# A change to a kernel

A Trainium2 kernel in raw Bass. Each change is traced through the code before it is run; then its result is given, and at the end why.

## The inputs

From the reference program:

~~~python
D_MODEL = 1024
BATCH = 1
SEQ = 512
DEPTH = 2
N_MIXERS = 2
EPS = 1e-6
NEG_INF = -1e30
HG_HEADS = 8
HG_DK = 128
HG_DV = D_MODEL // HG_HEADS
HG_CHUNK = 64
NSA_HEADS = 16
NSA_KV = 4
NSA_GROUP = NSA_HEADS // NSA_KV
NSA_HD = D_MODEL // NSA_HEADS
CMP_LEN = 32
CMP_STRIDE = 16
SEL_LEN = 64
SEL_TOPK = 16
WINDOW = 512
Q_BLOCK = 32
FORCED_SCORE = 1e4
D_FF = 2816
CONV_W = 3
DEPTH_2 = 1
D_MIX = D_MODEL
ATT_WIDTH = D_MIX // 2
POOL_WIDTH = D_MIX - ATT_WIDTH
HEAD_DIM = 64
N_HEADS = ATT_WIDTH // HEAD_DIM
IDX_HEADS = 4
IDX_DIM = 64
IDX_ROPE_DIM = 32
INDEX_TOPK = 256
POOL_WINDOWS = (2, 4, 8, 16)
N_POOL_GROUPS = len(POOL_WINDOWS)
POOL_CH = POOL_WIDTH // N_POOL_GROUPS
ROPE_THETA = 10000.0
NORM_EPS = 1e-6
Q_BLOCK_2 = 128
IN_SPLITS = (ATT_WIDTH, ATT_WIDTH, ATT_WIDTH, IDX_HEADS * IDX_DIM, IDX_DIM, IDX_HEADS, POOL_WIDTH)
IN_COLS = sum(IN_SPLITS)
_drawn_inputs = setup_inputs
def setup_inputs(seed=0):
    out = dict(first_inputs(seed))
    for name, value in second_inputs(seed + 1).items():
        if name != "x":
            out[name + "_2"] = value
    return out
def setup_inputs(seed=0):
    import zlib
    import numpy as np
    out = dict(_drawn_inputs(seed))
    spreads = {}
    factors = {'norm_mix': 4.153,
     'norm_ffn': 4.608,
     'hg_gnorm': 6.855,
     'nsa_cmp_pe': 4.018,
     'ffn_conv_b': 6.146,
     'ffn1_norm_2': 4.722,
     'mix_norm_2': 4.058,
     'q_norm_2': 8.0,
     'k_norm_2': 8.0,
     'ffn2_norm_2': 7.487,
     'pool_scale_2': 2.713}
    for name, (base, spread) in spreads.items():
        noise = np.random.default_rng([zlib.crc32(name.encode()), seed]).standard_normal(out[name].shape)
        drawn = base * np.exp(spread * noise) if base else spread * noise
        out[name] = __import__('jax').numpy.asarray(drawn.astype(out[name].dtype))
    for name, factor in factors.items():
        out[name] = (out[name] * factor).astype(out[name].dtype)
    return out
~~~

## The kernel

This version passes the check below. Parts that the changes do not touch are left out, as marked.

~~~python
import numpy as np
import concourse.bass as bass
import concourse.mybir as mybir
F32 = mybir.dt.float32
F32R = mybir.dt.float32r
I32 = mybir.dt.int32
ALU = mybir.AluOpType
ACT = mybir.ActivationFunctionType
AX = mybir.AxisListType
P = 128
S = 512
D = 1024
# ... lines 13 to 28 left out
    cols, at = [], {}
    def put(name, a):
        a = np.asarray(a, np.float32).reshape(P, -1)
        at[name] = (sum(c.shape[1] for c in cols), a.shape[1])
# ... lines 33 to 69 left out
    def at(self, key):
        if not self.table:
            return self.sem, 1
        return self.sem, self.table[self.name, key]
# ... lines 74 to 76 left out
    def wait_ge(self, sem, value):
        if self.passed.get(sem.name, 0) < value:
            self.e.wait_ge(sem, value)
            self.passed[sem.name] = value
# ... lines 81 to 88 left out
w_low mod_unit_added mod_ready small_vec vec_copied x_new scaled h_low dve_evac hg_placed hg_query hg_state head_scaled
# ... lines 90 to 101 left out
class Kernel:
# ... lines 103 to 131 left out
    def memory(self):
# ... lines 133 to 167 left out
        at = ar + 81920 + 5 * 512
# ... lines 169 to 185 left out
        at = [self.m_at]
# ... lines 187 to 230 left out
        place = {n: ar + 45056 + 8192 * j for j, n in enumerate(("t1", "t2", "t3", "t4"))}
        self.feat = {n: sb(f"feat_{n}", [P, 4, 2, 256], F32R, at=at) for n, at in place.items()}
        self.feat_raw = {n: sb(f"feat_raw_{n}", [P, 4, 2, 256], at=at) for n, at in place.items()}
        self.ring_hi = [sb(f"ring_hi{j}", [P, 2, S], F32R, at=place[n]) for j, n in enumerate(("t1", "t3"))]
        self.ring_lo = [sb(f"ring_lo{j}", [P, 2, S], F32R, at=place[n] + 4096) for j, n in enumerate(("t1", "t3"))]
# ... lines 236 to 265 left out
        io, at, used = self.io, {}, [0] * 4
# ... lines 267 to 283 left out
    def plan(self):
        io, self.unit = self.io, {}
        self.units, self.loads, self.load_at, self.slot, self.slot_before, self.raw_before = [], [], {}, [], [], []
        raw_held, split_held, turn = {}, {}, {"raw": 0, "split": 0}
        self.blocks = {}
        self.mod_b = self.v["ada_b"].rearrange("p (l a k) -> p l a k", l=2, a=6)
        def load(key, pieces, slot=None):
            if slot is None:
                slot, turn["raw"] = turn["raw"], (turn["raw"] + 1) % RAW
# ... lines 293 to 296 left out
        def unit(width, fast=None, slots=SPL):
# ... lines 298 to 318 left out
        def ffn(tag, gate_w, up_w, down_w):
            for g in range(PLAIN_GROUPS if tag in FAST else UP_GROUPS):
                pieces = both(gate_w, up_w, 2 * g)
                group((tag, g), lambda u, pieces=pieces: pieces(pairs_of(tag)[u]))
            if tag in FAST:
                for g in range(PLAIN_GROUPS, UP_GROUPS):
                    for name, w, k in (("a11", gate_w, 0), ("a12", gate_w, 1), ("a21", up_w, 0), ("a22", up_w, 1)):
                        self.blocks[tag, g, name] = w[512 * k:512 * k + 512, 256 * g:256 * g + 256].rearrange("(kk p) c -> p kk c", p=P)
                    for name in ("a11", "third", "a12", "a22", "chain"):
# ... lines 328 to 338 left out
        for kt in range(KD):
# ... lines 340 to 369 left out
            return self.loads[self.load_at[u]][1]
        return fast_slot(fast[1], WEIGHTS_IN.get(fast[2], PRODUCTS[fast[2]][0]))
    def raw(self, u):
        return self.w_raw[self.raw_slot(u)]
    def hi(self, u):
        return self.w_hi[self.slot[u]]
    def lo(self, u):
        return self.w_lo[self.slot[u]]
    def moving(self, feature, kt):
        if feature.startswith("t"):
            return self.feat[feature][:, kt, 0, :], self.feat[feature][:, kt, 1, :]
        kt, tok = kt + 4 * (feature[1] == "2"), slice(256 * (feature[2] == "2"), 256 * (feature[2] == "2") + 256)
        return self.h_hi[:, kt, tok], self.h_lo[:, kt, tok]
    def cb_of(self, tag, j):
        return self.gate_buf[:, j, :] if tag in FAST else self.cb[j][:, :]
    def half(self, t, width):
        if width > 512:
            return t[:, 0:width]
        return t[:, :].rearrange("p (a b) -> p a b", a=2)[:, :, 0:width]
MODS_HG, MODS_A = 40, 72
MODS_BESIDE_Q = 16
def mod_signal(m):
    return m % 4 if m < MODS_BESIDE_Q or MODS_HG <= m < MODS_A else m % 2
def mod_buffer(K, m):
    if m >= MODS_A:
        return K.m_acc[:, 2 + m % 2, :]
    if m < MODS_BESIDE_Q:
        return (K.m_raw[0][:, :], K.m_raw[1][:, :], K.m_acc[:, 2, :], K.m_acc[:, 3, :])[m % 4]
    return (K.m_raw[0][:, :], K.m_raw[1][:, :], K.m_acc[:, 4, :], K.w_raw[RAW][:, :])[mod_signal(m)]
def mods_beside(tag, n):
    if tag == "ffn_a":
        turn = n - 1 - (n > UP_GROUPS)
        return range(MODS_HG + 2 * turn, MODS_HG + 2 * turn + 2) if n != UP_GROUPS and 0 <= turn < (MODS_A - MODS_HG) // 2 else ()
    return range(MODS_A + n, MODS_A + n + 1) if tag == "ffn_b" and n < KD else ()
MOD_BESIDE = [(0, 2, 0), (0, 3, 1), (0, 4, 2), (0, 5, 3), (1, 0, 0), (1, 1, 0), (1, 2, 1), (1, 3, 2), (1, 4, 3), (1, 5, 4)]
POOL_SQUARES = ("hg", "ffn_a", "nsa")
HALVES = (1, 0)
PLAIN = {"ffn_b": "ffn_c", "ffn_c": "dsa_in", "dsa": "ffn_d"}
# ... lines 408 to 414 stand in the diff
            "p2": ("a12", "b21", "X"), "p4": ("a22", "t4", "Z"), "p3": ("s4", "b22", "Y")}
OPENING = ("p5", "p1", "p7", "p6")
WEIGHTS_IN = {"p5": "chain", "p6": "chain", "p3": "chain", "p7": "third"}
OPENS_WITH = {"chain": "a21", "third": "a11"}
LAST_READ = {"chain": "p3", "third": "p7", "a11": "p1", "a12": "p2", "a22": "p4"}
ADDED = {"p6": "a11", "p3": "a12"}
# ... lines 421 to 427 stand in the diff
    return up_banks(tag, g)["XYZW".index(role)]
def halves_of(tag):
    return (0, 1) if tag in ("ffn_c", "ffn_d") else HALVES
def pairs_of(h_tag):
    return (2, 3, 0, 1) if h_tag in ("ffn_c", "ffn_d") else (0, 1, 2, 3)
def up_banks(tag, g):
    first = 4 * ((g + (tag in ("ffn_c", "ffn_d"))) % 2)
    return range(first, first + 4)
OUT_PAIRS = {"hg": (0, 1, 2, 3), "nsa": (0, 1, 2, 3), "dsa": (2, 3, 0, 1)}
DSA_GROUPS = (("index", 1536, 324), ("k", 512, 512), ("q", 0, 512), ("u", 1860, 512), ("v", 1024, 512))
INDEX, KEYS, QUERIES, POOLED, VALUES = range(5)
DSA_LOW_BY_POOL = (7, 8, 9, 14, 18, 19)
TOP_K_ROUNDS = {5: 2, 6: 2, 7: 1, 8: 3, 9: 3, 10: 3, 11: 3, 12: 2, 13: 1, 14: 3, 15: 3, 16: 4, 17: 3}
def w_low(K, u):
    return K["w_low_pool" if u - K.unit["dsa", 0] in DSA_LOW_BY_POOL else "w_low"].at(u)
def norm_order(tag):
    return [4 * half + n for half in halves_of(tag) for n in range(4)]
def norm_bank(tag):
    return 4
def raw_free(K, e, key, before):
    if type(key) is tuple and key[1] == PLAIN_GROUPS:
        e.wait_ge(*K["unit_multiplied"].at(K.unit[key[0], 0] - 1))
    if type(before) is tuple:
        tag, g, name = before
        e.wait_ge(*K["w_low"].at(K.unit[tag, g, LAST_READ[name]]))
        for product, added in ADDED.items():
            if added == name:
                e.wait_ge(*K["pool_sum"].at((tag, g, PRODUCTS[product][0])))
    elif before is not None:
        e.wait_ge(*w_low(K, before))
def sync_program(K):
    nc, sp = K.nc, K.sp
    def weights(n):
        key, slot, pieces = K.loads[n]
        raw_free(K, sp, key, K.raw_before[n])
        for kk, cols, src in pieces:
            if kk is None:
                to = K.w_raw[slot][:, cols]
# ... lines 466 to 563 left out
    at = FIRST_SUMS_AT + KD * part + j
# ... lines 565 to 574 left out
def tensor_hgrn_first(K):
    pe, mm, u0 = K.pe, K.nc.tensor.matmul, K.unit["hg", "f"]
    for kt in range(KD):
# ... lines 578 to 581 left out
        if last:
            pe.wait_ge(*w_low(K, u))
# ... lines 584 to 590 left out
        else:
# ... lines 592 to 605 left out
            pe.wait_ge(*w_low(K, u))
# ... lines 607 to 613 left out
    for n in range(FIRST_TILES, KD):
        u = u0 + KD + n - FIRST_TILES
        hi, lo = K.hi(u), K.lo(u)
        pe.wait_ge(*w_low(K, u))
        for kt in range(KD):
# ... lines 619 to 650 left out
    for kt in norm_order(tag)[first:]:
# ... lines 652 to 662 left out
def tensor_unit_products(K, tag, u, items, done=None, midway=None):
    n = 0
    for at, (out, lhsT, rhs, start, stop) in enumerate(items):
# ... lines 666 to 678 left out
def feature_items(K, u, banks, moving=None, count=KD, by_bank=False, first=0):
# ... lines 680 to 684 left out
        kt, c, out = 2 * u[1] + kk, kk * 512 + n * P, K.ps[:, banks[n], :]
# ... lines 686 to 688 left out
def token_items(K, u, banks, width, by_bank=False, features=None, count=KD):
# ... lines 690 to 694 left out
        kt, w = 2 * u[1] + kk, slice(kk * 512, kk * 512 + width)
# ... lines 696 to 699 left out
def hid_items(K, u, n, banks, by_token, by_bank=False):
# ... lines 701 to 714 left out
def tensor_first_unit(K, h_tag, u0, banks, width=None):
    hi, lo = K.hi(u0), K.lo(u0)
    K.pe.wait_ge(*K["w_low"].at(u0))
    for kt in range(2):
# ... lines 719 to 734 left out
def tensor_group(K, h_tag, u0, banks, width=None, beside=None, tag=None, midway=None, first=False):
    pairs = pairs_of(h_tag)
    for u in range(4):
# ... lines 738 to 743 left out
        K.pe.wait_ge(*w_low(K, u0 + u))
        at = (u0 + u, pairs[u])
# ... lines 746 to 766 left out
def tensor_hgrn_beside(K, i):
    pe, (n, gi, u) = K.pe, beside_levels(i)
    at, banks, before = K.unit["hg", n, gi] + u, range(4, 8), beside_levels(i - 1) if i else ("q", 1, 3)
    pe.wait_ge(*K["w_low"].at(at))
    items = token_items(K, (at, u), banks, 512, by_bank=u == 3) if n == "v" else feature_items(K, (at, u), banks, by_bank=u == 3)
    for index, (out, lhsT, rhs, start, stop) in enumerate(items):
        if u == 0 and index < 12 and index % 3 == 0:
            evac_wait(K, pe, ("hg", before[0], 4 * before[1] + index // 3))
        ins = K.nc.tensor.matmul(out, lhsT, rhs, start=start, stop=stop)
        if u == 3 and index % 6 == 5 and index < 23:
            ins.then_inc(*K["feature_sum"].up((("hg_in", n, gi), index // 6)))
# ... lines 778 to 877 left out
        for after, fn in ((2, turn), (3, carry), (5, square_sum), (4, output)):
# ... lines 879 to 891 left out
    tile, at = K.decay_at[m] if m else (K.proj[:, 8:16, :].rearrange("p h t -> p (h t)"), 0)
# ... lines 893 to 906 left out
def tensor_out_unit(K, tag, i, u):
    gi, pair = HALVES[i], OUT_PAIRS[tag][u]
    at = K.unit[tag + "_out", gi] + u
    K.pe.wait_ge(*K["h_low"].at((tag + "_out", 2 * pair + 1)))
    K.pe.wait_ge(*w_low(K, at))
# ... lines 912 to 915 left out
def tensor_ffn(K, tag):
    pe = K.pe
    before = PLAIN_BEFORE.get(tag)
# ... lines 919 to 921 left out
    def emptied(g):
        if tag in FAST and g >= PLAIN_GROUPS:
# ... lines 924 to 930 left out
    for g in range(PLAIN_GROUPS if tag in FAST else UP_GROUPS):
# ... lines 932 to 935 left out
        tensor_group(K, tag, K.unit[tag, g], up_banks(tag, g), beside=beside if before and g == 0 else None,
                     first=g == 0 and not before)
    if tag in FAST:
        tensor_fast_up(K, tag, emptied)
    for h, half in enumerate(halves_of(tag)):
# ... lines 941 to 944 left out
        for pair in range(UP_GROUPS):
            u, final = K.unit[tag, "down"] + h * UP_GROUPS + pair, pair == UP_GROUPS - 1
            pe.wait_ge(*K["hid_low"].at((tag, h * UP_GROUPS + pair) if tag in FAST else (tag, pair, 1)))
            pe.wait_ge(*K["w_low"].at(u))
# ... lines 949 to 961 left out
                tensor_x_by_token(K, halves_of(tag)[1])
            if tag in MOD_AMID and h == 0 and pair == 8:
                part, slot = MOD_AMID[tag]
                emptied(UP_GROUPS - 1)
                pe.wait_ge(*K["mod_unit_added"].at((1, part, KD - 1)))
                tensor_mod_columns(K, (1, part), slot, 0)
            if tag == "ffn_a" and h and pair in MODS_IN_SECOND_HALF:
                part = MODS_IN_SECOND_HALF[pair]
                pe.wait_ge(*K["x_new"].at((tag, norm_order(tag)[3])))
                pe.wait_ge(*K["mod_unit_added"].at((1, part, KD - 1)))
                tensor_mod_columns(K, (1, part), part - 1, part + 3)
            if h and 1 <= pair < 5:
                if tag == "ffn_d":
                    tensor_store(K, pair - 1, halves_of(tag)[0])
def tensor_ffn_banks(K, tag, g):
    pe = K.pe
    if tag in PLAIN_BEFORE:
        before = PLAIN_BEFORE[tag]
        pe.wait_ge(*K["x_new"].at((before, norm_order(before)[4 * g + 3])))
        if g:
            pe.wait_ge(*K["rstd"].at((before, "ln")))
            if before == "ffn_b":
                pe.wait_ge(*K["final_step"].at("squares"))
        return
    before = {"ffn_a": "hg", "ffn_b": "nsa"}[tag]
    if g == 0:
        pe.wait_ge(*K["rstd"].at((before, "ln")))
    elif tag == "ffn_a":
        pe.wait_ge(*K["mod_ready"].at("mod10"))
    pe.wait_ge(*K["x_new"].at((before, 3)))
FREED_BY = {"X": "gate0", "Y": "gate1", "Z": "up0", "W": "u2"}
def fast_freed(K, tag, g, role):
    if role == "X" and tag not in PLAIN_BEFORE:
        return K["act_evac"].at((tag, "gate", g))
    return K["up_part"].at((tag, g, FREED_BY[role]))
def tensor_fast_up(K, tag, emptied):
    pe, ps = K.pe, K.ps
# ... lines 999 to 1005 stand in the diff
        if product == "p2":
            pe.wait_ge(*K["first_copied"].at((tag, g)))
        elif not opens:
            pe.wait_ge(*K["up_part"].at((tag, g, "up1" if product == "p3" else "u3")))
        if feature.startswith("t"):
            pe.wait_ge(*K["h_low"].at((tag, feature)))
        pe.wait_ge(*K["w_low"].at(u))
        hi, lo = K.hi(u), K.lo(u)
        for kt in range(4):
            m_hi, m_lo = K.moving(feature, kt)
            for f in range(2):
                out, w = ps[:, bank, f * 256:f * 256 + 256], slice(kt * 256 + f * P, kt * 256 + (f + 1) * P)
                K.nc.tensor.matmul(out, hi[:, w], m_hi, start=opens and kt == f == 0, stop=False, skip_group_check=True)
                K.nc.tensor.matmul(out, hi[:, w], m_lo, start=False, stop=False, skip_group_check=True)
                ins = K.nc.tensor.matmul(out, lo[:, w], m_hi, start=False, stop=kt == 3, skip_group_check=True)
        ins.then_inc(*K["unit_multiplied"].up(u))
def gate_items(K, u):
    items, hi, lo = [], K.hi(u[0]), K.lo(u[0])
    for kk in range(2):
        kt, c, out = 2 * u[1] + kk, slice(kk * 512, kk * 512 + 48), K.ps[0:48, 4, :]
        items += [(out, hi[:, c], K.h_hi[:, kt, :], kt == 0, False), (out, hi[:, c], K.h_lo[:, kt, :], False, False),
                  (out, lo[:, c], K.h_hi[:, kt, :], False, kt == KD - 1)]
    return items
def nsa_evac(K, e, gi):
    if gi == 4:
        e.wait_ge(*K["act_evac"].at(("nsa", gi, 2)))
    e.wait_ge(*K["dve_evac"].at(("nsa", gi, 3)))
def tensor_nsa_in(K):
    nc, pe = K.nc, K.pe
    def turn_pe(u):
        if u == 2:
            pe.wait_ge(*K.phase_landed.at("nsa"))
            pe.wait_ge(*K["dve_evac"].at(("nsa", 1, 0)))
            nc.tensor.transpose(K.ps[0:64, 4, 0:64], K.pe_rows[:, :], K.ident[0:64, 0:64]).then_inc(*K["pe_turned"].up(0))
    def hidden(u):
        if u == 0:
            nsa_evac(K, pe, 0)
# ... lines 1043 to 1065 left out
    for u in range(4):
        pe.wait_ge(*K["w_low"].at(u0 + u))
# ... lines 1068 to 1370 left out
def scalar_split(K, u):
# ... lines 1372 to 1375 left out
    if fast is not None and fast[2] in ADDED:
        act.wait_ge(*K["pool_sum"].at((*fast[:2], PRODUCTS[fast[2]][0])))
    elif fast is not None and fast[2] in WEIGHTS_IN:
# ... lines 1379 to 1383 left out
    K.nc.scalar.activation(K.half(K.hi(u), width), K.half(K.raw(u), width), ACT.Copy) \
# ... lines 1385 to 1433 left out
    for kt in range(KD):
# ... lines 1435 to 1446 left out
        kt = order[n]
# ... lines 1448 to 1459 left out
def scalar_norm_apply(K, tag, h_tag, bias, need=None):
# ... lines 1461 to 1463 left out
    for kt in range(KD):
        act.wait_ge(*K["scaled"].at((tag, kt)))
        hi, t = K.h_hi[:, kt, :], nt[kt % 4][:, :]
        K.nc.scalar.activation(hi, t, ACT.Identity, bias=bias(kt)).then_inc(*K["h_high"].up((h_tag, kt)))
# ... lines 1468 to 1471 left out
def scalar_norm(K, tag, h_tag, bias, need=None):
    scalar_rstd(K, tag)
    scalar_norm_apply(K, tag, h_tag, bias, need)
def plain_tile_free(K, e, tag, kt):
    if tag == "dsa":
        e.wait_ge(*K["unit_multiplied"].at(K.unit["dsa_out", HALVES[1]] + OUT_PAIRS["dsa"].index(kt // 2)))
def scalar_plain_high(K, tag, n):
    kt = norm_order(tag)[n]
# ... lines 1480 to 1484 left out
    kt = norm_order(tag)[n]
# ... lines 1486 to 1570 left out
        nc.scalar.activation(K.h_hi[:, h, :], hgrn_tiles(K, h)[0], ACT.Copy).then_inc(*K["h_high"].up(("hg_out", h)))
# ... lines 1572 to 1601 left out
        for after, fn in ((2, keep_turned), (5, rstd), (4, square), (6, high)):
# ... lines 1603 to 1607 left out
    for i, gi in enumerate(HALVES):
        u0 = K.unit[tag + "_out", gi]
        for u in range(4):
            if i and u < 2:
                scalar_squares(K, tag, 2 * u, 2 * u + 2)
            if 4 * i + u < 7:
                scalar_split(K, u0 + u + 2)
    scalar_squares(K, tag, 4, KD - 2)
    scalar_ln_exp(K)
    scalar_squares(K, tag, KD - 2, KD)
def scalar_dsa_out(K):
    for i, gi in enumerate(HALVES):
        u0 = K.unit["dsa_out", gi]
        for u in range(4):
            if i and u < 2:
                scalar_plain_square(K, "dsa", 2 * u)
                scalar_plain_square(K, "dsa", 2 * u + 1)
            elif i and u == 2:
                for n in range(4):
                    scalar_plain_high(K, "dsa", n)
            if 4 * i + u < 7:
                scalar_split(K, u0 + u + 2)
    for n in range(4, KD):
        if n == 6:
            scalar_split(K, u0 + 5)
        scalar_plain_high(K, "dsa", n)
    for n in range(4, KD):
        scalar_plain_square(K, "dsa", n)
def scalar_ln_exp(K):
    K.nc.scalar.add_instruction(mybir.InstLoadActFuncSet(name=K.nc.get_next_instruction_name(), act_func_set_id=LN_EXP, ins=[], outs=[]))
def scalar_mod_rows(K, layer, bank):
    K.act.wait_ge(*K["mod_rows"].at(layer))
    K.nc.scalar.activation(K.mod_rows[:, :], K.ps[:, bank:bank + 2, :].rearrange("p b c -> p (b c)"), ACT.Copy) \
        .then_inc(*K["mod_rows_kept"].up(layer))
def scalar_features(K, tag, u):
    before = PLAIN_BEFORE.get(tag)
    if before and 2 <= u < 4:
        for kt in range(4 * (u - 2), 4 * (u - 2) + 4):
# ... lines 1646 to 1653 stand in the diff
    nc, act, order, first = K.nc, K.act, fast_order(), K.unit[tag, PLAIN_GROUPS, "p5"]
    early = slice(0, 256)
    def first_sum(g):
        return K.ps[:, fast_bank(tag, g, "X"), :].rearrange("p (f t) -> p f t", f=2)
    def gate(g):
        act.wait_ge(*(K["up_part"].at((tag, g, "gate2")) if conv is None else K["hid_conv"].at((tag, g, 1, 2))))
        nc.scalar.activation(K.gate_buf[:, :, :], K.gate_buf[:, :, :], ACT.Silu).then_inc(*K["silu"].up((tag, g)))
    def begin_conv(g):
        wt, bias = K.v[f"conv_w{conv}"].rearrange("p (w k) -> p w k", w=3), K.v[f"conv_b{conv}"]
        act.wait_ge(*K["act_evac"].at((tag, "gate", g)))
        act.wait_ge(*K["up_part"].at((tag, g, "gate1")))
        act.wait_ge(*K["hid_gated"].at((tag, g - 1) if g > PLAIN_GROUPS else (tag, g - 1, 1)))
        for j in range(2):
            f = 2 * g + j
            nc.scalar.activation(K.gate_buf[:, j, :], K.gate_raw[:, j, :], ACT.Identity, bias=bias[:, f:f + 1], scale=wt[:, 2, f:f + 1]) \
            .then_inc(*K["act_evac"].up((tag, "conv", g, j)))
# ... lines 1670 to 1675 stand in the diff
                act.wait_ge(*K["up_part"].at((tag, g - 1, "gate1")))
            nc.scalar.activation(K.u2[:, :, :], first_sum(g), ACT.Copy).then_inc(*K["first_copied"].up((tag, g)))
            if conv is not None and g > PLAIN_GROUPS:
                gate(g - 1)
        elif product == "p2" and conv is not None:
            act.wait_ge(*K["unit_multiplied"].at(first + n))
            if g > PLAIN_GROUPS:
                act.wait_ge(*K["hid_conv"].at((tag, g - 1, 1, 2)))
            nc.scalar.activation(K.gate_raw[:, :, early], first_sum(g), ACT.Copy).then_inc(*K["act_evac"].up((tag, "gate", g)))
        elif product == "p3":
            if conv is None:
                gate(g)
            else:
                begin_conv(g)
        if g == UP_GROUPS - 1 and product in ("p7", "p6"):
            scalar_hid_high(K, tag, int(product == "p6"))
    if conv is not None:
        gate(UP_GROUPS - 1)
def scalar_hid_high(K, tag, n):
    pair, act = n % UP_GROUPS, K.act
    if n < 2:
        act.wait_ge(*K["unit_multiplied"].at(K.unit[tag, UP_GROUPS - 1, ("p5", "p7")[n]]))
    else:
        act.wait_ge(*K["unit_multiplied"].at(K.unit[tag, "down"] + n - 2))
    act.wait_ge(*K["hid_gated"].at((tag, pair, 1) if pair < PLAIN_GROUPS else (tag, pair)))
    K.nc.scalar.activation(K.ring_hi[n % 2][:, :, :], K.hid[:, 2 * pair:2 * pair + 2, :], ACT.Copy).then_inc(*K["hid_high"].up((tag, n)))
def scalar_ffn(K, tag, conv=False):
    nc, act = K.nc, K.act
    for g in range(PLAIN_GROUPS if tag in FAST else UP_GROUPS):
        u0 = K.unit[tag, g]
        for u in range(4):
            scalar_split(K, u0 + u + 2)
            if tag in FAST and (g, u) == (PLAIN_GROUPS - 1, 3):
                scalar_split(K, u0 + 6)
            if g == 0 and u == 2 and tag in PLAIN_BEFORE:
                scalar_plain_rstd(K, PLAIN_BEFORE[tag])
            if tag in FAST:
                scalar_features(K, tag, 4 * g + u)
        act.wait_ge(*K["unit_multiplied"].at(u0 + 3))
        if tag in FAST and g == PLAIN_GROUPS - 1:
            scalar_split(K, u0 + 7)
        for j in range(2):
            act.wait_ge(*(K["hid_conv"].at((tag, g, j, 2)) if conv else K["hid_scaled"].at((tag, g, j))))
            nc.scalar.activation(K.cb_of(tag, j), K.cb_of(tag, j), ACT.Silu).then_inc(*K["silu"].up((tag, g, j)))
        for j in range(0 if tag in FAST else 2):
# ... lines 1721 to 1726 stand in the diff
        scalar_split(K, down + n + 2)
        if tag in FAST and n + 2 < KF:
            scalar_hid_high(K, tag, n + 2)
        if tag == "ffn_d" and 5 <= n < 9:
            scalar_x_by_token(K, n - 5, halves_of(tag)[1])
        if tag != "ffn_d" and 0 <= n - UP_GROUPS < 4:
            if tag in PLAIN:
                scalar_plain_high(K, tag, n - UP_GROUPS)
                scalar_plain_square(K, tag, n - UP_GROUPS)
            else:
                scalar_squares(K, tag, n - UP_GROUPS, n - UP_GROUPS + 1)
    if tag in PLAIN:
        for n in range(4, KD):
            if n == 7:
                scalar_split(K, down + KF + 1)
            scalar_plain_high(K, tag, n)
        for n in range(4, KD):
            scalar_plain_square(K, tag, n)
    elif tag != "ffn_d":
        scalar_squares(K, tag, 4, KD - 2)
        scalar_ln_exp(K)
        scalar_squares(K, tag, KD - 2, KD)
def scalar_x_by_token(K, t, half):
    if t == 0:
        K.act.wait_ge(*K["unit_multiplied"].at(K.unit["ffn_d", "down"] - 1))
    K.act.wait_ge(*K["x_by_token"].at(t))
    K.nc.scalar.activation(K.out_tok[:, t, half * 512:(half + 1) * 512], K.ps[:, 4 + t, :], ACT.Copy).then_inc(*K["x_by_token_kept"].up(t))
def scalar_nsa_in(K):
    nc, act = K.nc, K.act
    def evac(gi, n):
        b = 4 * (gi % 2) + n
        act.wait_ge(*K["unit_multiplied"].at(K.unit["nsa", gi] + 3))
        if gi == 0:
            for half in range(2):
                ins = nc.scalar.activation(K.nc_kv[0:64, n // 2, n % 2 * 2 + half, :], K.ps[64 * half:64 * half + 64, b, :], ACT.Copy)
            ins.then_inc(*K["act_evac"].up(("nsa", gi, n)))
        elif gi < 3:
            for half in range(2):
# ... lines 1765 to 1788 left out
        at, w = ROW_AT[t], (t + 1) * P
# ... lines 1790 to 1794 left out
        at, w = {4: (0, 512), 6: (1024, 256)}[bank]
# ... lines 1796 to 1923 left out
        at, w = ROW_AT[t], (t + 1) * P
# ... lines 1925 to 1929 left out
        at, w = {4: (0, 512), 6: (1024, 256)}[bank]
# ... lines 1931 to 1985 left out
def vector_split(K, u):
# ... lines 1987 to 1992 left out
    K.nc.vector.tensor_tensor(K.half(K.lo(u), width), K.half(K.raw(u), width), hi, ALU.subtract) \
        .then_inc(*K["w_low"].up(u))
def vector_mod_unit(K, m):
    dve, (layer, part, slot), kt = K.dve, MOD_BESIDE[m // KD], m % KD
    raw, acc, c = mod_buffer(K, m), K.m_acc[:, slot, :], K.cvec[:, kt:kt + 1]
    dve.wait_ge(*K.mod_landed[mod_signal(m)].at(m))
    if kt == 0:
        ins = K.nc.vector.tensor_scalar(acc, raw, c, None, ALU.mult)
    else:
        dve.wait_ge(*K["mod_unit_added"].at((layer, part, kt - 1)))
        ins = K.nc.vector.scalar_tensor_tensor(acc, raw, c, acc, ALU.mult, ALU.add)
# ... lines 2004 to 2019 left out
def vector_start(K):
# ... lines 2021 to 2056 left out
    def low(kt):
        dve.wait_ge(*K["h_high"].at(("whole", kt)))
        nc.vector.tensor_tensor(K.h_lo[:, kt, :], K.h_whole[kt % 2][:, :], K.h_hi[:, kt, :].bitcast(F32), ALU.subtract) \
            .then_inc(*K["h_low"].up(("hg_in", kt)))
# ... lines 2061 to 2085 left out
    low(0)
# ... lines 2087 to 2089 left out
    for kt in range(KD):
# ... lines 2091 to 2100 left out
        if kt + 1 < KD:
            low(kt + 1)
# ... lines 2103 to 2116 left out
def vector_norm_apply(K, tag, h_tag, scale, bias, need=None):
# ... lines 2118 to 2122 left out
    def low(kt):
        t, hi, lo = nt[kt % 4][:, :], K.h_hi[:, kt, :].bitcast(F32), K.h_lo[:, kt, :]
        dve.wait_ge(*K["h_high"].at((h_tag, kt)))
        nc.vector.scalar_tensor_tensor(lo, t, bias(kt), hi, ALU.add, ALU.subtract).then_inc(*K["h_low"].up((h_tag, kt)))
    for kt in range(KD):
        nc.vector.scalar_tensor_tensor(nt[kt % 4][:, :], K.xT[:, kt, :], scale(kt), rstd[:, :], ALU.mult, ALU.mult) \
            .then_inc(*K["scaled"].up((tag, kt)))
        if kt:
            low(kt - 1)
        if kt == 2:
            vector_split(K, first_unit(K, h_tag) + 1)
    low(KD - 1)
def vector_plain_low(K, tag, n):
    kt = norm_order(tag)[n]
# ... lines 2137 to 2214 left out
def vector_hgrn_mix(K):
# ... lines 2216 to 2292 left out
    def low(h):
        dve.wait_ge(*K["h_high"].at(("hg_out", h)))
        dve.wait_ge(*K["hg_out"].at(h))
        nc.vector.tensor_tensor(K.h_lo[:, h, :], hgrn_tiles(K, h)[0], K.h_hi[:, h, :].bitcast(F32), ALU.subtract) \
            .then_inc(*K["h_low"].up(("hg_out", h)))
# ... lines 2298 to 2326 left out
    for i in range(KD + 6):
# ... lines 2328 to 2333 left out
        for after, fn in ((3, states), (5, normed), (6, low)):
            if 0 <= i - after < KD:
                fn(i - after)
def vector_add_to_x(K, tag, kt, gain):
    x = K.xT[:, kt, :]
    if tag.startswith("ffn"):
        last = K.unit[tag, "down"] + (halves_of(tag).index(kt // 4) + 1) * UP_GROUPS - 1
# ... lines 2341 to 2349 left out
def vector_norm_tail(K, tag, gain):
    order = norm_order(tag)
    vector_add_to_x(K, tag, order[4], gain)
    vector_add_to_x(K, tag, order[5], gain)
    vector_square_sum(K, tag, 4)
    vector_add_to_x(K, tag, order[6], gain)
    vector_square_sum(K, tag, 5)
    vector_add_to_x(K, tag, order[7], gain)
def vector_out_proj(K, tag, gain, beside=None):
    K.dve.wait_ge(*K["mod_ready"].at("ms04" if tag == "hg" else "ms14"))
    if tag == "hg":
        K.dve.wait_ge(*K.x_landed.at("back"))
    for i, gi in enumerate(HALVES):
        u0 = K.unit[tag + "_out", gi]
        for u in range(4):
            if 4 * i + u < 7:
                vector_split(K, u0 + u + 2)
            if beside and 4 * i + u < 7:
                vector_mod_unit(K, 8 * beside + 4 * i + u)
        for n in range(4 if i == 0 else 0):
            vector_add_to_x(K, tag, 4 * gi + n, gain)
    vector_norm_tail(K, tag, gain)
    if beside:
        vector_mod_unit(K, 8 * beside + 7)
def vector_dsa_out(K):
    for i, gi in enumerate(HALVES):
        u0 = K.unit["dsa_out", gi]
        for u in range(4 if i == 0 else 3):
            if i and u == 2:
                for n in range(4):
                    vector_plain_low(K, "dsa", n)
            vector_split(K, u0 + u + 2)
        if i == 0:
            for n in range(4):
                vector_add_to_x(K, "dsa", 4 * gi + n, lambda kt: 1.0)
    vector_plain_tail(K, "dsa", lambda kt: 1.0, u0 + 5)
def feature_raw(K, tag, kt):
    return K["h_high"].at((tag, "raw", kt)) if tag in PLAIN_BEFORE else K["pool_sum"].at((tag, "raw", kt // 2))
# ... lines 2388 to 2410 stand in the diff
def vector_feature_low(K, tag, name):
    K.dve.wait_ge(*K["h_high"].at((tag, name)))
    K.nc.vector.tensor_tensor(K.feat[name][:, :, 1, :], K.feat_raw[name][:, :, 1, :], K.feat[name][:, :, 0, :].bitcast(F32), ALU.subtract) \
        .then_inc(*K["h_low"].up((tag, name)))
def vector_fast_up(K, tag, conv):
    nc, dve, first, before = K.nc, K.dve, K.unit[tag, PLAIN_GROUPS, "p5"], PLAIN_BEFORE.get(tag)
    gate_buf, gate_raw, u2 = K.gate_buf, K.gate_raw, K.u2[:, :, :]
    early, late = slice(0, 256), slice(256, 512)
    part = lambda g, name: K["up_part"].at((tag, g, name))
    made = lambda g, name: K["up_part"].up((tag, g, name))
    two = lambda g: K.hid[:, 2 * g:2 * g + 2, :]
    over = lambda tokens, n: K.rstd_of[before][:, tokens].unsqueeze(1).broadcast_to([P, 2, n])
    def bank(g, role):
        return K.ps[:, fast_bank(tag, g, role), :].rearrange("p (f t) -> p f t", f=2)
    def end_conv(g):
        wt = K.v[f"conv_w{conv}"].rearrange("p (w k) -> p w k", w=3)
        for sh in (1, 2):
            for j in range(2):
                f = 2 * g + j
                dve.wait_ge(*(K["act_evac"].at((tag, "conv", g, j)) if sh == 1 else K["hid_conv"].at((tag, g, j, 1))))
                nc.vector.scalar_tensor_tensor(gate_buf[:, j, sh:S], gate_raw[:, j, 0:S - sh], wt[:, 2 - sh, f:f + 1], gate_buf[:, j, sh:S],
                                               ALU.mult, ALU.add).then_inc(*K["hid_conv"].up((tag, g, j, sh)))
    def gated(g):
        dve.wait_ge(*K["silu"].at((tag, g)))
        dve.wait_ge(*(part(g, "up0") if before is None else part(g, "scaled")))
        nc.vector.tensor_tensor(two(g), two(g), gate_buf[:, :, :], ALU.mult).then_inc(*K["hid_gated"].up((tag, g)))
    order = fast_order()
    for n, (g, product) in enumerate(order):
        if g > PLAIN_GROUPS and product == "p5":
            if conv is None:
                gated(g - 1)
            else:
                end_conv(g - 1)
        elif product == "p7":
            if conv is not None and g > PLAIN_GROUPS:
                gated(g - 1)
            if before == "ffn_b" and g - PLAIN_GROUPS < KD:
                vector_final_x(K, g - PLAIN_GROUPS)
        dve.wait_ge(*K["unit_multiplied"].at(first + n))
        if product == "p6":
            dve.wait_ge(*K["first_copied"].at((tag, g)))
            nc.vector.tensor_tensor(u2, bank(g, "W"), u2, ALU.subtract).then_inc(*made(g, "u2"))
            dve.wait_ge(*part(g, "u2"))
            nc.vector.tensor_tensor(two(g)[:, :, late], u2, bank(g, "Z"), ALU.add).then_inc(*made(g, "u3"))
            dve.wait_ge(*part(g, "u3"))
            nc.vector.tensor_tensor(two(g)[:, :, late], two(g)[:, :, late], bank(g, "Y"), ALU.subtract).then_inc(*made(g, "up1"))
        elif product == "p2" and conv is None:
            dve.wait_ge(*K["hid_gated"].at((tag, g - 1) if g > PLAIN_GROUPS else (tag, g - 1, 1)))
            nc.vector.tensor_tensor(gate_buf[:, :, early], bank(g, "X"), over(early, 256), ALU.mult).then_inc(*made(g, "gate0"))
        elif product == "p4":
            nc.vector.tensor_tensor(two(g)[:, :, early], u2, bank(g, "Z"), ALU.add).then_inc(*made(g, "up0"))
        elif product == "p3":
            late_gate = gate_buf if conv is None else gate_raw
            nc.vector.tensor_tensor(late_gate[:, :, late], bank(g, "Y"), u2, ALU.subtract).then_inc(*made(g, "gate1"))
            if conv is None:
                dve.wait_ge(*part(g, "gate1"))
                nc.vector.tensor_tensor(gate_buf[:, :, late], gate_buf[:, :, late], over(late, 256), ALU.mult).then_inc(*made(g, "gate2"))
                nc.vector.tensor_tensor(two(g), two(g), over(slice(0, S), S), ALU.mult).then_inc(*made(g, "scaled"))
# ... lines 2469 to 2474 stand in the diff
    if conv is not None:
        end_conv(UP_GROUPS - 1)
    gated(UP_GROUPS - 1)
def vector_hid_low(K, tag, n):
    pair, ring = n % UP_GROUPS, n % 2
    K.dve.wait_ge(*K["hid_high"].at((tag, n)))
    K.nc.vector.tensor_tensor(K.ring_lo[ring][:, :, :], K.hid[:, 2 * pair:2 * pair + 2, :], K.ring_hi[ring][:, :, :].bitcast(F32), ALU.subtract) \
        .then_inc(*K["hid_low"].up((tag, n)))
def vector_ffn(K, tag, gain, conv=None):
    nc, dve, cb = K.nc, K.dve, [K.cb_of(tag, j) for j in range(2)]
    before = PLAIN_BEFORE.get(tag)
    if conv is not None:
        wt, bias = K.v[f"conv_w{conv}"].rearrange("p (w k) -> p w k", w=3), K.v[f"conv_b{conv}"]
    for g in range(PLAIN_GROUPS if tag in FAST else UP_GROUPS):
        u0, banks = K.unit[tag, g], up_banks(tag, g)
        for u in range(4):
            vector_split(K, u0 + u + 2)
            if g == 0 and u == 2 and before == "ffn_b":
                vector_final_rstd(K)
            if tag in FAST:
                if (g, u) == (PLAIN_GROUPS - 1, 3):
                    vector_split(K, u0 + 6)
                vector_features(K, tag, 4 * g + u)
            elif g == 1 and before == "ffn_b":
                vector_final_x(K, 2 * u)
                vector_final_x(K, 2 * u + 1)
        dve.wait_ge(*K["unit_multiplied"].at(u0 + 3))
        gates, ups = [K.ps[:, banks[j], :] for j in range(2)], [K.ps[:, banks[2 + j], :] for j in range(2)]
        if conv is not None:
            for j in range(2):
                f = 2 * g + j
                if g and tag not in FAST:
                    dve.wait_ge(*K["hid_high"].at((tag, g - 1, j)))
                nc.vector.tensor_scalar(cb[j], gates[j], wt[:, 2, f:f + 1], bias[:, f:f + 1], ALU.mult, ALU.add) \
                    .then_inc(*K["hid_conv"].up((tag, g, j, 0)))
            for sh in (1, 2):
                for j in range(2):
                    f = 2 * g + j
                    dve.wait_ge(*K["hid_conv"].at((tag, g, j, sh - 1)))
                    nc.vector.scalar_tensor_tensor(cb[j][:, sh:S], gates[j][:, 0:S - sh], wt[:, 2 - sh, f:f + 1], cb[j][:, sh:S],
                                                   ALU.mult, ALU.add).then_inc(*K["hid_conv"].up((tag, g, j, sh)))
        else:
            factors = K.rstd_of[before][:, :]
            if g == 0:
                dve.wait_ge(*(K["final_step"].at("product") if before == "ffn_b" else K["rstd"].at(before)))
            for j in range(2):
                if g and tag not in FAST:
                    dve.wait_ge(*K["hid_high"].at((tag, g - 1, j)))
                nc.vector.tensor_tensor(cb[j], gates[j], factors, ALU.mult).then_inc(*K["hid_scaled"].up((tag, g, j)))
            ups = [K.up_scaled[j][:, :] for j in range(2)]
            for j in range(2):
# ... lines 2526 to 2531 stand in the diff
                dve.wait_ge(*K["hid_scaled"].at((tag, g, 2 + j)))
            nc.vector.tensor_tensor(K.hid[:, 2 * g + j, :] if tag in FAST else cb[j], cb[j], ups[j], ALU.mult).then_inc(*K["hid_gated"].up((tag, g, j)))
        for j in range(0 if tag in FAST else 2):
            hi = K.hid_hi[:, 2 * g + j, :]
            dve.wait_ge(*K["hid_high"].at((tag, g, j)))
            nc.vector.tensor_tensor(K.hid_lo[:, 2 * g + j, :], cb[j], hi.bitcast(F32), ALU.subtract) \
                .then_inc(*K["hid_low"].up((tag, g, j)))
    if tag in FAST:
        vector_fast_up(K, tag, conv)
    down, order = K.unit[tag, "down"], norm_order(tag)
    if tag == "ffn_c":
        dve.wait_ge(*K["x_new"].at(("final", KD - 1)))
    for n in range(KF - 1):
        vector_split(K, down + n + 2)
        if tag in FAST and n + 2 < KF:
            vector_hid_low(K, tag, n + 2)
        for m in mods_beside(tag, n):
            vector_mod_unit(K, m)
        if tag in MOD_AMID and n == 9:
            vector_mod_add(K, 1, MOD_AMID[tag][0], 0)
            if tag == "ffn_a":
                vector_scales(K, 1, 1, "norm_mix")
        if tag == "ffn_a" and n - UP_GROUPS - 2 in MODS_IN_SECOND_HALF:
            vector_mod_add(K, 1, MODS_IN_SECOND_HALF[n - UP_GROUPS - 2], MODS_IN_SECOND_HALF[n - UP_GROUPS - 2] + 3)
        if n == UP_GROUPS:
            for kt in order[:4]:
                vector_add_to_x(K, tag, kt, gain)
        if tag in PLAIN and 0 <= n - UP_GROUPS < 4:
            vector_plain_low(K, tag, n - UP_GROUPS)
        if tag == "ffn_d" and 2 <= n - UP_GROUPS < 6:
            vector_store(K, n - UP_GROUPS - 2, order[0] // 4)
    if tag in PLAIN:
        vector_plain_tail(K, tag, gain, down + KF + 1)
    elif tag == "ffn_d":
        for t in range(TT):
            vector_add_by_token(K, t, halves_of(tag)[1], gain(0))
    else:
        vector_norm_tail(K, tag, gain)
# ... lines 2570 to 2626 left out
def vector_nsa_mix(K):
# ... lines 2628 to 2630 left out
        at, w, head = ROW_AT[t], (t + 1) * P, unit_of(u)[1]
# ... lines 2632 to 2645 left out
    def low(p):
        dve.wait_ge(*K["h_high"].at(("nsa_out", p)))
        nc.vector.tensor_tensor(K.h_lo[:, p, :], K.ps[:, OUT_BANK, :], K.h_hi[:, p, :].bitcast(F32), ALU.subtract) \
            .then_inc(*K["h_low"].up(("nsa_out", p)))
# ... lines 2650 to 2676 left out
    for n in range(UNITS + 4):
        if n >= 7 and n % 4 == 3:
            low((n - 7) // 4)
# ... lines 2680 to 2789 left out
    at, w = ROW_AT[t], (t + 1) * P
# ... lines 2791 to 2798 left out
def vector_dsa_mix(K):
# ... lines 2800 to 2804 left out
        at, w = {5: (512, 512), 6: (1024, 256)}[bank]
# ... lines 2806 to 2809 left out
    def low(v):
        dve.wait_ge(*K["h_high"].at(("dsa_out", v)))
        nc.vector.tensor_tensor(K.h_lo[:, v, :], K.ps[:, OUT_BANK, :], K.h_hi[:, v, :].bitcast(F32), ALU.subtract) \
            .then_inc(*K["h_low"].up(("dsa_out", v)))
# ... lines 2814 to 2817 left out
    for n in range(HEADS + 4):
# ... lines 2819 to 2834 left out
        if n >= 5 and n % 2:
            low((n - 5) // 2)
# ... lines 2837 to 2849 left out
    for m in range(5):
        o, w = K.const_at[f"level{m}"]
        K.nc.gpsimd.dma_start(K.c2[f"level{m}"], K.io["const2"][:, o:o + w]).then_inc(*K.levels_landed.more("hg"))
    for m in range(18 + STEP_BEHIND):
        gpsimd_mod_load(K, m)
        if 7 <= m < 14:
            gpsimd_decay(K, m - 6)
    gpsimd_hgrn_mix(K)
    for m in range(34, 39):
        gpsimd_mod_load(K, m)
    gpsimd_squares(K, "hg")
    gpsimd_mod_load(K, 39)
    gpsimd_features_raw(K, "ffn_a")
    gpsimd_sums(K, "ffn_a")
    for m in range(MODS_HG, MODS_HG + 24):
        gpsimd_mod_load(K, m)
    for n in range(1, 4):
        gpsimd_square(K, "ffn_a", n)
        for m in range(MODS_HG + 22 + 2 * n, MODS_HG + 24 + 2 * n):
            gpsimd_mod_load(K, m)
    for m in range(MODS_HG + 30, MODS_A):
        gpsimd_mod_load(K, m)
    gpsimd_phase(K, "nsa", "ffn_a")
    gpsimd_nsa(K)
    gpsimd_squares(K, "nsa")
    gpsimd_features_raw(K, "ffn_b")
    gpsimd_sums(K, "ffn_b")
    for m in range(MODS_A, 80):
        gpsimd_mod_load(K, m)
    gpsimd_plain_squares(K, "ffn_b")
    if "ffn_c" in FAST:
        gpsimd_sums(K, "ffn_c")
    gpsimd_plain_squares(K, "ffn_c")
    gpsimd_phase(K, "dsa", "ffn_c")
    gpsimd_dsa(K)
    gpsimd_plain_squares(K, "dsa")
    gpsimd_sums(K, "ffn_d")
def gpsimd_features_raw(K, tag):
# ... lines 2888 to 2894 stand in the diff
    def add(g, name, block, after, value):
        slot = fast_slot(g, after)
        K.pool.wait_ge(*value)
        out = K.w_raw[slot][:, :].rearrange("p (kk c) -> p kk c", kk=4)
        K.nc.gpsimd.dma_start(out, K.blocks[tag, g, block], accum_op=ALU.add).then_inc(*K.sum_landed[sum_signal(g, after)].up((tag, g, name), 16))
    def landed(g, name):
        return K.raw_landed[fast_slot(g, name)].at((tag, g, name))
    def first(g):
        add(g, "s1", "a22", "chain", landed(g, "chain"))
    def third(g):
        add(g, "s3", "a21", "third", landed(g, "third"))
    def summed(g, product, after):
        chain, block = K.w_raw[fast_slot(g, "chain")][:, :], ADDED[product]
        K.pool.wait_ge(*K.raw_landed[fast_slot(g, block)].at((tag, g, block)))
        K.pool.wait_ge(*K["w_low"].at(K.unit[tag, g, after]))
        K.nc.gpsimd.tensor_tensor(chain, chain, K.w_raw[fast_slot(g, block)][:, :], ALU.add).then_inc(*K["pool_sum"].up((tag, g, PRODUCTS[product][0])))
    first(PLAIN_GROUPS)
    third(PLAIN_GROUPS)
    for g in range(PLAIN_GROUPS, UP_GROUPS):
        summed(g, "p6", "p5")
        if g + 1 < UP_GROUPS:
            first(g + 1)
        summed(g, "p3", "p6")
        if g + 1 < UP_GROUPS:
            third(g + 1)
def gpsimd_square(K, tag, n):
    sq, acc, order = K.scratch[tag][0], K.sq_sum[tag], norm_order(tag)
    K.pool.wait_ge(*K["squared"].at((tag, order[n])))
    if n > 1:
        K.pool.wait_ge(*K["squares_added"].at((tag, n - 1)))
    K.nc.gpsimd.tensor_tensor(acc[:, :], sq[0][:, :] if n == 1 else acc[:, :], sq[n % 2][:, :], ALU.add) \
        .then_inc(*K["squares_added"].up((tag, n)))
def gpsimd_squares(K, tag):
    for n in range(1, 4):
        gpsimd_square(K, tag, n)
def gpsimd_plain_squares(K, tag):
    for n in range(1, 4):
        for s in PLAIN_SUMS[tag]:
# ... lines 2933 to 2940 left out
    kt = m % KD
    started, ahead = (0, 4 if m < MODS_BESIDE_Q else 2) if m < MODS_HG else (MODS_HG, 4) if m < MODS_A else (MODS_A, 2)
    if m - ahead >= started:
        before = MOD_BESIDE[(m - ahead) // KD]
# ... lines 2945 to 3053 left out
def gpsimd_dsa(K):
    nc, pool = K.nc, K.pool
    def low(u):
        pool.wait_ge(*K["w_high"].at(u))
        hi = K.hi(u)[:, :].bitcast(F32)
        nc.gpsimd.tensor_tensor(K.lo(u)[:, :], K.raw(u)[:, :], hi, ALU.subtract).then_inc(*K["w_low_pool"].up(u))
# ... lines 3060 to 3084 left out
    for u in DSA_LOW_BY_POOL[:3]:
        low(K.unit["dsa", 0] + u)
    rotate("k", K.tk, 1)
    low(K.unit["dsa", 0] + DSA_LOW_BY_POOL[3])
    rotate("q", K.tq, 0)
    for u in DSA_LOW_BY_POOL[4:]:
        low(K.unit["dsa", 0] + u)
# ... lines 3092 to 3116 left out
    K = Kernel(nc, io, const_at, table)
# ... lines 3118 to 3142 left out
~~~

## The check

Each version is built for the chip and then run in the instruction-level simulator with its race detector on. The run must end, and the outputs must be finite and agree with the reference within bounds. A version can fail by a data race, a semaphore race, a deadlock, NaN or inf, wrong values, a read of memory that it has not written, or a refusal by the build. The simulator fills memory that was never written with NaN and refuses most reads of bytes that still belong to an earlier tile.

## Change 1, to the kernel above

~~~diff
--- before.py
+++ after.py
@@ -408,7 +408,7 @@
 PLAIN_BEFORE = {h_tag: tag for tag, h_tag in PLAIN.items()}
 PLAIN_SUMS = {"ffn_b": ("ffn_b", "final"), "ffn_c": ("ffn_c",), "dsa": ("dsa",)}
 FAST = ("ffn_a", "ffn_b", "ffn_c", "ffn_d")
-PLAIN_GROUPS = 2
+PLAIN_GROUPS = 1
 MORE_RAW = 6
 FAST_SPL = 3
 PRODUCTS = {"p5": ("s1", "t1", "Y"), "p1": ("a11", "b11", "X"), "p7": ("s3", "t3", "Z"), "p6": ("s2", "t2", "W"),
@@ -421,7 +421,7 @@
 def fast_order():
     return [(g, p) for g in range(PLAIN_GROUPS, UP_GROUPS) for p in PRODUCTS]
 def fast_slot(g, name):
-    return ("chain", "third", "a11", "a12", "a22").index(name) + (0 if g % 2 else 5)
+    return ("chain", "third", "a11", "a12", "a22").index(name) + (5 if (g - PLAIN_GROUPS) % 2 == 0 else 0)
 def sum_signal(g, name):
     return 2 * (g % 2) + (name == "third")
 def fast_bank(tag, g, role):
@@ -999,7 +999,9 @@
     for g, product in fast_order():
         u, (_, feature, role) = K.unit[tag, g, product], PRODUCTS[product]
         bank, opens = fast_bank(tag, g, role), product in OPENING
-        if g < PLAIN_GROUPS + 2:
+        if g < 2:
+            tensor_ffn_banks(K, tag, g)
+        elif g < PLAIN_GROUPS + 2:
             emptied(g - 2)
         elif opens:
             pe.wait_ge(*fast_freed(K, tag, g - 2, role))
@@ -1646,8 +1648,8 @@
             K.act.wait_ge(*K["x_new"].at((before, kt)))
             K.nc.scalar.activation(K.features_raw[:, kt, :], K.xT[:, kt, :], ACT.Copy, scale=K.plain_gain[before][:, kt:kt + 1]) \
                 .then_inc(*K["h_high"].up((tag, "raw", kt)))
-    if u >= 4:
-        name = ("t1", "t3", "t2", "t4")[u - 4]
+    if 2 <= u:
+        name = ("t1", "t3", "t2", "t4")[u - 2]
         K.act.wait_ge(*K["feature_made"].at((tag, name)))
         K.nc.scalar.activation(K.feat[name][:, :, 0, :], K.feat_raw[name][:, :, 1, :], ACT.Copy).then_inc(*K["h_high"].up((tag, name)))
 def scalar_fast_up(K, tag, conv):
@@ -1670,6 +1672,8 @@
     for n, (g, product) in enumerate(order):
         if 0 < n < len(order) + SPL - 3:
             scalar_split(K, first + n + 3)
+        if n == 1:
+            scalar_features(K, tag, 5)
         if product == "p1":
             act.wait_ge(*K["unit_multiplied"].at(first + n))
             if g > PLAIN_GROUPS:
@@ -1721,6 +1725,7 @@
             act.wait_ge(*K["hid_gated"].at((tag, g, j)))
             nc.scalar.activation(K.hid_hi[:, 2 * g + j, :], K.cb[j][:, :], ACT.Copy).then_inc(*K["hid_high"].up((tag, g, j)))
     if tag in FAST:
+        scalar_features(K, tag, 4)
         scalar_fast_up(K, tag, {"ffn_a": 0, "ffn_b": 1}.get(tag))
     down = K.unit[tag, "down"]
     for n in range(KF - 1):
@@ -2388,23 +2393,23 @@
 def vector_features(K, tag, u):
     nc, dve, raw = K.nc, K.dve, K.features_raw
     early, late = slice(0, 256), slice(256, 512)
-    if u in (3, 4):
-        for kt in range(4 * u - 12, 4 * u - 8):
+    if u in (2, 3):
+        for kt in range(4 * u - 8, 4 * u - 4):
             dve.wait_ge(*feature_raw(K, tag, kt))
     def made(name, a, b):
         nc.vector.tensor_tensor(K.feat_raw[name][:, :, 1, :], a, b, ALU.subtract).then_inc(*K["feature_made"].up((tag, name)))
     def low(name):
         vector_feature_low(K, tag, name)
-    if u == 3:
+    if u == 2:
         made("t1", raw[:, 0:4, early], raw[:, 0:4, late])
+    elif u == 3:
+        low("t1")
+        made("t3", raw[:, 0:4, late], raw[:, 4:8, late])
     elif u == 4:
-        made("t3", raw[:, 0:4, late], raw[:, 4:8, late])
-        low("t1")
-    elif u == 5:
         dve.wait_ge(*K["feature_made"].at((tag, "t3")))
         made("t2", raw[:, 0:4, early], K.feat_raw["t3"][:, :, 1, :])
         low("t3")
-    elif u == 6:
+    elif u == 5:
         dve.wait_ge(*K["feature_made"].at((tag, "t2")))
         made("t4", raw[:, 4:8, early], K.feat_raw["t2"][:, :, 1, :])
         low("t2")
@@ -2469,6 +2474,8 @@
         if 0 < n < len(order) + SPL - 3:
             vector_split(K, first + n + 3)
         if n == 1:
+            vector_features(K, tag, 5)
+        if n == 2:
             vector_feature_low(K, tag, "t4")
         if g == UP_GROUPS - 1 and product in ("p6", "p2"):
             vector_hid_low(K, tag, int(product == "p2"))
@@ -2526,6 +2533,7 @@
                 nc.vector.tensor_tensor(ups[j], K.ps[:, banks[2 + j], :], factors, ALU.mult).then_inc(*K["hid_scaled"].up((tag, g, 2 + j)))
         if tag in FAST and g == PLAIN_GROUPS - 1:
             vector_split(K, u0 + 7)
+            vector_features(K, tag, 4)
         for j in range(2):
             dve.wait_ge(*K["silu"].at((tag, g, j)))
             if conv is None:
@@ -2888,7 +2896,7 @@
     K.pool.wait_ge(*K["h_low"].at((tag, KD - 1)))
     for j in range(4):
         two = slice(2 * j, 2 * j + 2)
-        K.pool.wait_ge(*K["w_low"].at(K.unit[tag, 0] + min(j + 3, 5)))
+        K.pool.wait_ge(*K["w_low"].at(K.unit[tag, 0] + min(j + 1, 3)))
         K.nc.gpsimd.tensor_tensor(K.features_raw[:, two, :], K.h_hi[:, two, :].bitcast(F32), K.h_lo[:, two, :].bitcast(F32), ALU.add) \
             .then_inc(*K["pool_sum"].up((tag, "raw", j)))
 def gpsimd_sums(K, tag):
~~~

### Trace

**Step 1. Hunks in order.**
- `PLAIN_GROUPS` 2→1: groups 1..10 become fast in all four FFNs (D_FF 2816 in 256-column groups gives `UP_GROUPS` 11).
- `fast_slot`: the "+5" goes to `(g - PLAIN_GROUPS) % 2 == 0`, so odd g uses raw slots 5..9 and even g uses 0..4.
- `tensor_fast_up`: g=1 calls `tensor_ffn_banks`, and g=2 calls `emptied(0)`.
- `scalar_features`: t1, t3, t2, t4 at u=2, 3, 4, 5.
- `scalar_fast_up`: adds features 5 at n=1. `scalar_ffn`: adds features 4 before the fast part.
- `vector_features`: renumbered to u=2..5. Calls are added at 4 (after `vector_split(K, u0 + 7)`) and at 5 (n=1), and the t4 low moves to n=2.
- `gpsimd_features_raw`: waits on `w_low` of unit 0 + `min(j + 1, 3)`.

**Step 2. Can the feature chain deadlock between ACT and DVE?**
ACT at u=2 copies raw 0..3 (plain tags), then waits for `feature_made` t1. DVE at u=2 waits for those raws and makes t1.

ACT at u=3 copies raw 4..7, then waits for t3. DVE at u=3 runs `low("t1")`, whose `h_high` came from ACT at u=2, then makes t3.

DVE features 4 makes t2 from t3 and lowers t3, whose high part ACT wrote at u=3. ACT features 4 follows its silus, and DVE reaches t2 before it waits on `silu`. No cycle there.

At n=1, ACT issues split first+4 and waits for t4. DVE waits for product p1, splits, waits `feature_made` t2 and makes t4, then lowers t2 from ACT's earlier t2. Product p1 needs only `w_low` of u0+5, split at u=3. At n=2, DVE lowers t4.

PE needs t1 at p5, t3 at p7, t2 at p6 (n=3) and t4 at p4 (n=5). Each is produced without needing that product. The chain progresses.

**Step 3. Do the raw features for ffn_a arrive?**
Pool waits for `w_low` of units 1, 2, 3, 3. DVE issues unit 3's low at u=1, by `vector_split(K, u0 + u + 2)`, ahead of features at u=2. The highest unit waited on therefore precedes the consumer. The old bound of 5 would have needed u=3; the new bound fits.

**Step 4. Banks.**
For ffn_a, g=1 has banks 4..7, g=2 has 0..3 and g=3 has 4..7. At g=1, `tensor_ffn_banks` waits for `mod_ready` and `x_new`, or for the previous norm's `rstd` on the plain tags. At g=2, `emptied(0)` concerns a plain group, since `0 >= PLAIN_GROUPS` is false; its body is left out. From g=3, openers wait on `fast_freed(tag, g - 2, role)`, and g-2=1 is now a fast group that signals those names. The index shift is consistent.

**Step 5. Gate and conv waits at the first fast group.**
`hid_gated` is taken at `(tag, g - 1, 1)` when g=1, which is the key plain group 0 signals. `scalar_hid_high` uses `(tag, pair, 1)` only for pair 0. Both agree with who increments.

**Step 6. Raw slots on the first and middle trips.**
g=1 takes 5..9, g=2 takes 0..4, g=3 takes 5..9. `load` turns plain loads round modulo `RAW`. With slots 0..9 and `MORE_RAW = 6`, `RAW` comes out as 4, so plain loads use 0..3 and `w_raw[RAW]` is slot 4. Reuse is guarded in `raw_free` by `w_low` of `LAST_READ[name]` and, for a11 and a12, by the pool sum.

For the down projection, slots 0..3 now follow g=10. The chain's last reader, p3, has its split issued before the down splits, so SP's wait is met.

**Step 7. Who else writes those slots?**
`mod_buffer` returns `K.w_raw[RAW][:, :]` when `mod_signal(m)` is 3 for 40 ≤ m < 72, that is m=43, 47 and so on. Pool issues the first of these loads straight after `gpsimd_sums(K, "ffn_a")`, in `for m in range(MODS_HG, MODS_HG + 24)`. Which fast block sits in slot 4 at that point?

Name index 4 is "a22", offset 0. Before the change offset 0 belonged to odd g, so its last user was g=9. After the change it belongs to even g, so its last user is g=10, the last group.

**Step 8. What orders the m=43 load against a22 of g=10?**
Pool's last act in the sums is `summed(10, "p3", "p6")`. It waits for a12's landing and for `w_low` of p6 at g=10, then adds into the chain slot.

The order in `PRODUCTS` is p5, p1, p7, p6, p2, p4, p3. a22 is read raw by p4, as `LAST_READ` says, and that split comes two units after p6. `w_low` of p6 therefore says nothing of p4's high copy on ACT or its subtraction on DVE.

In the old layout the last reader of slot 4 was p4 of g=9. DVE's in-order split sequence put that before p6 of g=10, so Pool's wait covered it. That cover is gone.

**Step 9. Does the mod load wait for itself?**
For m=43, `started, ahead` is `(MODS_HG, 4)`, and `m - ahead` is 39, below 40. The printed wait branch is skipped for m=40..43. The following lines are left out, so any further wait there cannot be seen.

The gap is wide. Splits of p2 and p4 are spaced by PE products of 24 matmuls each, because the split slots rotate over few buffers. Pool needs only one add and a few DMA issues to reach m=43. The DMA can land on a22 before or during p4's split. Pool's waits name a11, a12, third and chain landings, never a22 of g=10.

**Step 10. Other tags.**
The mods from 72 on use `m_acc`, so ffn_b meets no slot-4 write. ffn_c and ffn_d have no mod loads. The fault sits in ffn_a alone.

**Step 11. Weighing.**
Features, banks, gate keys and slot rotation hold on the printed lines. The swapped slot halves leave a22 of group 10 in `w_raw[4]`, while Pool's modulation load of m=43 overwrites it with no printed order after p4's split. The race detector should meet that unordered DMA write against ACT and DVE reads before any value is compared. A wait in the hidden part of the mod load would be the only rescue. The forecast is a data race.

Verdict before the run: it fails with a data race (chance of passing: 17 in 100).

### Result

The version passed the check.

## Why change 1 passed

A near version failed with a data race:

~~~text
RaceCondition: Single-core race (core 0)
READ(feat_raw_t3_169) without proper synchronization with prior op WRITE(feat_t3_165) which is DVE instruction #382, but this READ is only synchronized with DVE instructions through #378.
Prior Instruction I-20173 : DVE TensorTensor wait:S[h_high]>=34 out=[dt.float32r@feat_t3_165_set+256:[[2048, 128], [512, 4], [1, 256]]] in=[dt.float32@feat_raw_t3_169_set+256:[[2048, 128], [512, 4], [1, 256]], dt.float32@feat_t3_165_set:[[2048, 128], [512, 4], [1, 256]]] op=AluOpType.subtract  update:S[h_low]++1
[cut]
~~~

From that version to this one:

~~~diff
--- before.py
+++ after.py
@@ -2407,11 +2407,11 @@
         made("t3", raw[:, 0:4, late], raw[:, 4:8, late])
     elif u == 4:
-        low("t3")
         dve.wait_ge(*K["feature_made"].at((tag, "t3")))
         made("t2", raw[:, 0:4, early], K.feat_raw["t3"][:, :, 1, :])
+        low("t3")
     elif u == 5:
-        low("t2")
         dve.wait_ge(*K["feature_made"].at((tag, "t2")))
         made("t4", raw[:, 4:8, early], K.feat_raw["t2"][:, :, 1, :])
+        low("t2")
 def vector_feature_low(K, tag, name):
     K.dve.wait_ge(*K["h_high"].at((tag, name)))
~~~

`feat[name]` and `feat_raw[name]` are built at the same address, both from `place.items()`, so the raw difference in `[:, :, 1, :]` is overwritten in place by its own low part in `vector_feature_low`. But t2 is made from raw t3, and t4 from raw t2. Each raw value must therefore be read before its low is written.

The passing version keeps that order: under `u == 4` `made("t2", ...)` stands before `low("t3")`, and under `u == 5` `made("t4", ...)` before `low("t2")`. The kernel before the change had the same order.

In the near version `low("t3")` comes first. The message names the pair: the write to feat_t3 (I-20173, a subtract into the +256 half) and a later read of feat_raw_t3, which by the code is `made("t2")`, the only read of raw t3 issued after that low. The wait in front of that read is for `feature_made` of t3, which DVE incremented before #382, so it does not cover #382; the message says that the read is ordered only through #378. A wait would not have repaired it: t2 would use the residue of t3 instead of t3, which is wrong on a chip too (not run). The aliasing and order come from the code. The Trainium skill's VectorE page adds that a same-engine read-after-write is not safe without a wait. `low("t1")` before `made("t3")` is harmless, since t3 reads only `raw`.

The trace in hindsight. The collision drawn in steps 8 to 11 did not occur: "leaves a22 of group 10 in `w_raw[4]`, while Pool's modulation load of m=43 overwrites it". Step 6 took `RAW` as 4 without a printed definition, and step 9 admitted that further waits of the load could not be seen, yet step 11 turned that into a forecast of a race. The run reported none. The slot parity was counted correctly, but the collision rested on things not shown, so it was an open question rather than a finding.

Step 2 did visit the place: "DVE features 4 makes t2 from t3 and lowers t3". It tested only for deadlock. It never noted that `feat` and `feat_raw` take the same addresses from `place`, which shows that this order is needed.

Step 4 was loose: for ffn_b at g=1, `tensor_ffn_banks` waits only for `x_new`, neither `mod_ready` nor `rstd`.

To carry over. When a change reschedules steps over buffers that share an address, list for each in-place overwrite every later reader of the old value, and check that each reader is issued before it; issue order alone does not settle the synchronization, which is a separate check. Do not forecast a collision from a constant or a wait that is not printed.
